# A change to a kernel

A Trainium2 kernel in Tile. Each change is traced through the code before it is run; then its result is given, and at the end why.

## The inputs

From the reference program:

~~~python
D_MODEL = 1024
BATCH = 1
SEQ = 256
DEPTH = 2
CHUNK = 64
LRU_WIDTH = D_MODEL // 2
LRU_BLOCKS = 8
LRU_BLOCK_DIM = LRU_WIDTH // LRU_BLOCKS
CONV_WIDTH = 4
LRU_C = 8.0
SB_HEADS = 8
SB_HEAD_DIM = (D_MODEL - LRU_WIDTH) // SB_HEADS
SB_WIDTH = SB_HEADS * SB_HEAD_DIM
MIX_WIDTH = LRU_WIDTH + SB_WIDTH
IN_WIDTH = 2 * LRU_WIDTH + 3 * SB_WIDTH
Q_BLOCK = 128
D_FF = 3 * D_MODEL
N_EXPERTS = 8
TOP_K = 2
EXPERT_BLOCK = 256
N_DENSE = (DEPTH + 1) // 2
N_MOE = DEPTH // 2
NORM_EPS = 1e-6
kernel_name = 'hymba_rglru_stickbreaking_moe_trunk'
_drawn_inputs = setup_inputs
def setup_inputs(seed: int = 0) -> dict:
    key = jax.random.key(seed)
    ks = jax.random.split(key, 24)
    f32 = jnp.float32
    nrm = lambda k, shp, sc: jax.random.normal(k, shp, f32) * sc
    a0 = jax.random.uniform(ks[9], (DEPTH, LRU_WIDTH), f32, 0.9, 0.999)
    sig = a0 ** (1.0 / LRU_C)
    lru_lambda = jnp.log(sig) - jnp.log1p(-sig)
    return {
        'x': nrm(ks[0], (BATCH, SEQ, D_MODEL), 1.0),
        'mix_norm': 1.0 + nrm(ks[1], (DEPTH, D_MODEL), 0.01),
        'w_in': nrm(ks[2], (DEPTH, D_MODEL, IN_WIDTH), D_MODEL ** -0.5),
        'conv_w': nrm(ks[3], (DEPTH, CONV_WIDTH, LRU_WIDTH), CONV_WIDTH ** -0.5),
        'conv_b': nrm(ks[4], (DEPTH, LRU_WIDTH), 0.01),
        'w_rgate': nrm(ks[5], (DEPTH, LRU_BLOCKS, LRU_BLOCK_DIM, LRU_BLOCK_DIM), LRU_BLOCK_DIM ** -0.5),
        'b_rgate': nrm(ks[6], (DEPTH, LRU_BLOCKS, LRU_BLOCK_DIM), 0.01),
        'w_igate': nrm(ks[7], (DEPTH, LRU_BLOCKS, LRU_BLOCK_DIM, LRU_BLOCK_DIM), LRU_BLOCK_DIM ** -0.5),
        'b_igate': nrm(ks[8], (DEPTH, LRU_BLOCKS, LRU_BLOCK_DIM), 0.01),
        'lru_lambda': lru_lambda,
        'lru_out_norm': 1.0 + nrm(ks[10], (DEPTH, LRU_WIDTH), 0.01),
        'sb_out_norm': 1.0 + nrm(ks[11], (DEPTH, SB_WIDTH), 0.01),
        'w_out': nrm(ks[12], (DEPTH, MIX_WIDTH, D_MODEL), MIX_WIDTH ** -0.5),
        'ffn_norm': 1.0 + nrm(ks[13], (DEPTH, D_MODEL), 0.01),
        'dense_w_gate': nrm(ks[14], (N_DENSE, D_MODEL, D_FF), D_MODEL ** -0.5),
        'dense_w_up': nrm(ks[15], (N_DENSE, D_MODEL, D_FF), D_MODEL ** -0.5),
        'dense_w_down': nrm(ks[16], (N_DENSE, D_FF, D_MODEL), D_FF ** -0.5),
        'router_w': nrm(ks[17], (N_MOE, D_MODEL, N_EXPERTS), D_MODEL ** -0.5),
        'moe_w_gate': nrm(ks[18], (N_MOE, N_EXPERTS, D_MODEL, D_FF), D_MODEL ** -0.5),
        'moe_w_up': nrm(ks[19], (N_MOE, N_EXPERTS, D_MODEL, D_FF), D_MODEL ** -0.5),
        'moe_w_down': nrm(ks[20], (N_MOE, N_EXPERTS, D_FF, D_MODEL), D_FF ** -0.5),
        'final_norm': 1.0 + nrm(ks[21], (D_MODEL,), 0.01),
    }
def setup_inputs(seed=0):
    import zlib
    import numpy as np
    out = dict(_drawn_inputs(seed))
    spreads = {}
    factors = {'mix_norm': 3.086,
     'b_rgate': 8.0,
     'b_igate': 8.0,
     'lru_out_norm': 6.894,
     'sb_out_norm': 7.732,
     'ffn_norm': 4.482,
     'final_norm': 5.49}
    for name, (base, spread) in spreads.items():
        noise = np.random.default_rng([zlib.crc32(name.encode()), seed]).standard_normal(out[name].shape)
        drawn = base * np.exp(spread * noise) if base else spread * noise
        out[name] = __import__('jax').numpy.asarray(drawn.astype(out[name].dtype))
    for name, factor in factors.items():
        out[name] = (out[name] * factor).astype(out[name].dtype)
    return out
~~~

## The kernel

This version passes the check below. Parts that the changes do not touch are left out, as marked.

~~~python
import math
import concourse.bass as bass
import concourse.tile as tile
from concourse import mybir
from concourse._compat import with_exitstack
F32 = mybir.dt.float32
F32R = mybir.dt.float32r
BF16 = mybir.dt.bfloat16
I32 = mybir.dt.int32
AF = mybir.ActivationFunctionType
OP = mybir.AluOpType
AX = mybir.AxisListType
PSUM = bass.MemoryType.PSUM
P = 128
D = 1024
KC = D // P
SEQ = 256
NB = SEQ // P
# ... lines 19 to 23 left out
FF = 3072
# ... lines 25 to 27 left out
E = 8
EPS = 1e-6
NEG = -1.0e30
RING = 8
# ... lines 32 to 34 left out
TILES = (3, 3, 3, 3, 3, 2, 2, 2)
PLACES = (0, 5, 1, 6, 2, 3, 7, 4)
FEW = TILES.index(2)
TT = max(TILES)
CAP = 32 * TT
QN = 4
QW = D // QN
ES = FF // D
@with_exitstack
def trunk(ctx, tc, x, mix_norm, w_in, conv_w, conv_b, w_rgate, b_rgate, w_igate, b_igate, lru_lambda,
# ... lines 45 to 47 left out
    ACT, DVE, POOL, PE = nc.scalar, nc.vector, nc.gpsimd, nc.tensor
    const = ctx.enter_context(tc.tile_pool(name="const", bufs=1))
    ring = ctx.enter_context(tc.tile_pool(name="ring", bufs=RING))
    wsp = tc.alloc_tile_pool(name="wsp", bufs=PIECES, side="right", reuse_waits="tile")
# ... lines 52 to 66 left out
    def slot_of_ring():
        pool = ring
        if more_ring:
            at = count[0] % (RING + sum(n for _, _, n in more_ring))
# ... lines 71 to 75 left out
    def load(blocks, between=None):
        t = slot_of_ring()
        at = 0
# ... lines 79 to 97 left out
    def piece(halves, i):
        r = halves[i // 2][:, i % 2 * 1024:(i % 2 + 1) * 1024]
        hi = wsp.tile([P, 1024], F32R, tag="whi", name="whi")
        lo = wsp.tile([P, 1024], F32R, tag="wlo", name="wlo")
        ACT.activation(hi, r, AF.Copy)
        DVE.tensor_tensor(lo, r, hi.bitcast(F32), op=OP.subtract)
        return hi, lo
    def piece_cols(halves, f):
        r = halves[f // 2].rearrange("p (k f) -> p k f", f=256)[:, :, f % 2 * P:(f % 2 + 1) * P]
        hi = wsp.tile([P, 1024], F32R, tag="whi", name="whi")
        lo = wsp.tile([P, 1024], F32R, tag="wlo", name="wlo")
# ... lines 109 to 113 left out
        PE.matmul(ps, sh, mh, start=start, stop=False)
        PE.matmul(ps, sh, ml, start=False, stop=False)
        PE.matmul(ps, sl, mh, start=False, stop=stop)
    tpool = tc.alloc_tile_pool(name="rows", bufs=1, side="right", reuse_waits="tile")
    setup = tc.alloc_tile_pool(name="setup", bufs=1, reuse_waits="tile")
    xs = [const.tile([P, D], F32, name=f"x{tb}") for tb in range(NB)]
# ... lines 120 to 136 left out
    row0, r0 = {}, 0
# ... lines 138 to 143 left out
    POOL.iota(jp, pattern=[[1, P]], base=0, channel_multiplier=-1)
    jq = setup.tile([P, P], I32, name="jq")
    POOL.iota(jq, pattern=[[1, P]], base=0, channel_multiplier=1)
    ident = const.tile([P, P], F32, name="ident")
    DVE.tensor_scalar(ident, jp, 0.0, None, op0=OP.is_equal)
# ... lines 149 to 162 left out
    DVE.tensor_scalar(identb, jp, 0.0, None, op0=OP.is_equal)
# ... lines 164 to 168 left out
    pt = bank_w("gt")
# ... lines 170 to 178 left out
    def vectors():
        pt = bank_w("vt")
# ... lines 181 to 186 left out
        DVE.tensor_tensor(ab, lam, neg, op=OP.min)
        DVE.tensor_scalar(neg, neg, 0.0, None, op0=OP.max)
        ACT.activation(ex, ab, AF.Exp)
        POOL.tensor_scalar(q, ex, 2.0, None, op0=OP.add)
        DVE.reciprocal(q, q)
        POOL.tensor_tensor(q, q, ex, op=OP.mult)
        POOL.tensor_tensor(q2, q, q, op=OP.mult)
# ... lines 194 to 197 left out
        POOL.tensor_tensor(acc, acc, q, op=OP.mult)
        POOL.tensor_scalar(acc, acc, 2.0, None, op0=OP.mult)
        POOL.tensor_tensor(acc, acc, neg, op=OP.add)
        POOL.tensor_scalar(spc, acc, 4.0, None, op0=OP.mult)
    def rstd_of(ss, n, name):
        r = const.tile([P, n], F32, tag="rstd", name=name, bufs=6)
        POOL.tensor_scalar(r, ss, EPS, None, op0=OP.add)
        POOL.tensor_tensor(r, r, half[:, :n], op=OP.pow)
        return r
    def rstd_of_halves(ss0, ss1):
        r = const.tile([P, 1], F32, tag="rstdf", name="rstdf", bufs=2)
        POOL.tensor_scalar(r, ss0, ss1, EPS, op0=OP.add, op1=OP.add)
        POOL.tensor_tensor(r, r, half[:, :1], op=OP.pow)
        return r
    def rstd_rows(tb, junk):
        ss = const.tile([P, 1], F32, tag="ss", name="ss", bufs=2)
        ACT.activation(junk, xs[tb], AF.Square, scale=1.0 / 32.0, accum_out=ss)
# ... lines 215 to 217 left out
        DVE.tensor_tensor(lo, src, hi.bitcast(F32), op=OP.subtract)
    def transposed(tb, hf, quarter=None):
        pt = bank_w("ht")
# ... lines 221 to 224 left out
    class Norm:
        def __init__(self, name, layer, pool):
            self.hi = pool.tile([P, KC, SEQ], F32R, tag="thi", name="hhi", bufs=2)
            self.lo = pool.tile([P, KC, SEQ], F32R, tag="tlo", name="hlo", bufs=2)
# ... lines 229 to 245 left out
    BLOCKS = [(tb, hf) for tb in range(NB) for hf in range(2)]
# ... lines 247 to 260 left out
    def mixer(layer, pool, norm, first, late):
        wi = w_in[layer]
        hhi, hlo, rs = norm.hi, norm.lo, norm.rs
# ... lines 264 to 272 left out
        for tb in range(NB):
            ps = bank_a("vps")
# ... lines 275 to 288 left out
        for tb in range(NB):
# ... lines 290 to 296 left out
        class Proj:
            def __init__(self, c0):
                self.raw = [load(b) for b in cols_by_half(wi, c0)]
            def chunk(self, f):
                hi, lo = piece_cols(self.raw, f)
# ... lines 302 to 314 left out
        def gates(c):
            ps = bank_w("gates")
# ... lines 317 to 337 left out
        yhi = norm.pool.tile([P, KC, SEQ], F32R, tag="thi", name="yhi", bufs=2)
        ylo = norm.pool.tile([P, KC, SEQ], F32R, tag="tlo", name="ylo", bufs=2)
# ... lines 340 to 363 left out
        def transposes(hd):
            pt = bank_w("wt")
# ... lines 366 to 373 left out
        def values(c):
            ps = bank_w("av")
# ... lines 376 to 381 left out
            ACT.activation(sq[:, c], ps[:, :SEQ], AF.Square, scale=inv)
            ACT.activation(yhi[:, CC + c], ps[:, :SEQ], AF.Copy, scale=gv)
            DVE.scalar_tensor_tensor(ylo[:, CC + c], ps[:, :SEQ], gv, yhi[:, CC + c].bitcast(F32),
                                     op0=OP.mult, op1=OP.subtract)
        sq = gi
        def stats(sq, name):
            pq = bank_w(name)
            for c in range(1, CC):
                POOL.tensor_tensor(sq[:, 0], sq[:, 0], sq[:, c], op=OP.add)
            for tb in range(NB):
                PE.matmul(pq[:, tb:tb + 1], sq[:, 0, tb * P:(tb + 1) * P], ones[:, 0:1], start=True, stop=True)
            ms = const.tile([P, NB], F32, tag="ms", name="ms", bufs=2)
            DVE.tensor_copy(ms, pq[:, :NB])
            return rstd_of(ms, NB, name)
        def lru_out(c, acc):
            g1, t = xp[:, c, 4:], th[:, c]
            DVE.tensor_tensor(g1, acc, rB, op=OP.mult)
            ACT.activation(t, g1, AF.Square)
            POOL.tensor_scalar(t, t, 0.044715, 1.0, op0=OP.mult, op1=OP.add)
            POOL.tensor_tensor(t, t, g1, op=OP.mult)
            ACT.activation(t, t, AF.Sigmoid, scale=2.0 * (2.0 / math.pi) ** 0.5)
            POOL.tensor_tensor(g1, g1, xc[:, c], op=OP.mult)
            DVE.tensor_tensor(g1, g1, t, op=OP.mult)
            gv = vec("gl", layer, c)
            ACT.activation(yhi[:, c], g1, AF.Copy, scale=gv)
            DVE.scalar_tensor_tensor(ylo[:, c], g1, gv, yhi[:, c].bitcast(F32), op0=OP.mult, op1=OP.subtract)
            ACT.activation(th[:, c], g1, AF.Square, scale=inv)
# ... lines 409 to 412 left out
        for c in range(CC):
            acc = pj.chunk(c)
            DVE.tensor_tensor(qT[:, c], acc[:, None, :].to_broadcast([P, 2, SEQ]), rM, op=OP.mult)
# ... lines 416 to 436 left out
        out_proj(1, out_pieces(layer, 1), yhi, ylo, r, None,
                 lambda tb: r.append(stats(gi, "rb") if tb == 0 else stats(th, "rl")))
        return yhi, ylo, r[1:]
# ... lines 440 to 442 left out
    def out_proj(grp, pcs, yhi, ylo, r, hook, before=None):
        def part(ps, tb, hf, i):
            k = grp * CC + i
            t = slice(tb * P, (tb + 1) * P)
            w = slice(hf * 512, (hf + 1) * 512)
            mm3(ps, yhi[:, k, t], ylo[:, k, t], pcs[i][0][:, w], pcs[i][1][:, w], i == 0, i == 3)
        def update(ps, tb, hf):
            w = slice(hf * 512, (hf + 1) * 512)
            DVE.scalar_tensor_tensor(xs[tb][:, w], ps, r[0][:, tb:tb + 1], xs[tb][:, w], op0=OP.mult, op1=OP.add)
        for tb in range(NB):
            for hfs in ((0, 1),) if hook is None or tb == 0 else ((0,), (1,)):
                pss = [bank_a("po") for _ in hfs]
                for i in range(4):
                    for hf, ps in zip(hfs, pss):
                        part(ps, tb, hf, i)
# ... lines 458 to 461 left out
                for hf, ps in zip(hfs, pss):
                    update(ps, tb, hf)
                    if hook:
                        hook(2 * tb + hf, 4)
    class Stream:
        def __init__(self, sources):
            self.sources, self.raw, self.n, self.ready = list(sources), [None, None], 0, []
        def take(self, n=1, ahead=PIECES - 2):
            if n == 1:
                ahead = min(ahead, max(2, (4 * len(self.sources) - self.n) // 4))
            while len(self.ready) < n + ahead and (self.n % 4 or self.n // 4 < len(self.sources)):
# ... lines 473 to 475 left out
                self.ready.append(piece(self.raw, self.n % 4))
# ... lines 477 to 481 left out
    def plan(jobs):
        yield "g", jobs[0], 0
        for at, job in enumerate(jobs):
            for s in range(NS):
# ... lines 486 to 490 left out
                elif at + 1 < len(jobs):
                    yield "g", jobs[at + 1], 0
                yield "last" if s + 1 == NS and at + 1 == len(jobs) else "d", job, s
    def ffn_slabs(jobs):
        for name, job, s in plan(jobs):
            if name in "gu":
                yield cols(job.wg if name == "g" else job.wu, s * FS)
            else:
                yield rows_by_half(job.wd, s * FS) if name == "last" and job.nt == 1 else rows(job.wd, s * FS)
    class Rows:
        def __init__(self, nt, wg, wu, wd, scales=None):
            self.nt, self.wg, self.wu, self.wd, self.scales = nt, wg, wu, wd, scales
    def swiglu(pool, jobs, extra, stream=None):
        pending = []
        def hooks(name, job, s, i):
            if (name == "g" or name == "d" and s == NS - 2 and job is jobs[-1]) and i == 1 and pending:
                turned.append(turn(*pending.pop(), name == "d"))
            extra(name, job, s, i)
        stream = stream or Stream(ffn_slabs(jobs))
        def up(job, s, name):
            ps = [bank_w(name) for _ in range(job.nt)]
            def part(i, n, p):
                for j in range(2):
                    k = i * 2 + j
                    t = slice(n * P, (n + 1) * P)
                    c = slice(j * 512, (j + 1) * 512)
                    mm3(ps[n], job.hi[:, k, t], job.lo[:, k, t], p[0][:, c], p[1][:, c], k == 0, k == KC - 1)
            if s == 0 and name == "g" and job.nt > 1:
                pcs = stream.take(4, PIECES - 4)
                for n in range(job.nt):
                    for i in range(4):
                        part(i, n, pcs[i])
                        hooks("first", job, n, i)
            else:
                for i in range(4):
# ... lines 526 to 528 left out
                    hooks(name, job, s, i)
            return ps
        def gate(job, s):
            acts = []
            for n, p in enumerate(up(job, s, "g")):
                a = pool.tile([P, FS], F32, tag="act", name="act", bufs=job.nt)
                ACT.activation(a, p, AF.Silu, scale=job.scales[n] if job.scales else 1.0)
                acts.append(a)
            return acts
        def turn(job, acts, spare):
            nt = job.nt
            if nt == 1 and spare:
                t = pool.tile([P, KC, P], F32R, tag="ehi", name="ahl", bufs=1)
# ... lines 542 to 545 left out
            for n in range(nt):
                pt = bank_w("at")
                for f in range(FC):
                    PE.transpose(pt[:, f * P:(f + 1) * P], acts[n][:, f * P:(f + 1) * P], ident)
                t = slice(n * P, (n + 1) * P)
                split_out(ahi[:, :, t], alo[:, :, t], pt.rearrange("p (k t) -> p k t", k=FC))
            return ahi, alo
        def down(job, s, last, ahi, alo):
# ... lines 554 to 556 left out
            def part(f, n, hf, p, q):
                t = slice(n * P, (n + 1) * P)
                c = slice(q * 512, (q + 1) * 512)
                mm3(job.accs[n][hf], ahi[:, f, t], alo[:, f, t], p[0][:, c], p[1][:, c],
                    s == 0 and f == 0, s == NS - 1 and f == FC - 1)
            if last and nt > 1:
                pcs = stream.take(4, PIECES - 4)
                for n in range(nt):
                    for hfs in ((0,), (1,)) if n else ((0, 1),):
                        for f in range(FC):
                            for hf in hfs:
                                part(f, n, hf, pcs[f], hf)
                                hooks("last", job, 2 * n + hf, f)
                        for hf in hfs:
                            hooks("last", job, 2 * n + hf, FC)
            elif last:
                for i in range(4):
# ... lines 574 to 576 left out
                    hooks("last", job, s, i)
            else:
                for f in range(FC):
# ... lines 580 to 583 left out
                    hooks("d", job, s, f)
        def times(job, acts, ups):
            for a, b, q in zip(acts, ups, range(job.nt)):
                if job.scales:
                    DVE.scalar_tensor_tensor(a, b, job.scales[q], a, op0=OP.mult, op1=OP.mult)
                else:
                    DVE.tensor_tensor(a, a, b, op=OP.mult)
        turned = []
        for name, job, s in plan(jobs):
            if name == "g":
                acts = gate(job, s)
            elif name == "u":
                times(job, acts, up(job, s, "u"))
                pending.append((job, acts))
            else:
                down(job, s, name == "last", *turned.pop(0))
    def dense(job, pool, stream, late, hook):
        def hooks(name, job, s, i):
            if name == "first" and s == 0 and i == 0:
                late()
            if name == "first" and s + 1 == NB and i == 3:
# ... lines 605 to 607 left out
            if name == "last":
                if i == FC:
                    tb, hf = BLOCKS[s]
                    w = slice(hf * 512, (hf + 1) * 512)
                    DVE.tensor_tensor(xs[tb][:, w], xs[tb][:, w], job.accs[tb][hf], op=OP.add)
                hook(s, i)
        swiglu(pool, [job], hooks, stream)
    class Route:
        def __init__(self, j, layer, pool, tpool, grow):
            self.grow, self.g, self.pool = grow, (lambda k: vec("ffn", layer, k)), pool
            scratch = tpool.tile([P, 2, CC, P], F32, tag="bd", name="scratch").rearrange("p a b c -> p (a b c)")
            square = lambda i: scratch[:, i * E * E:(i + 1) * E * E].rearrange("p (a b) -> p a b", b=E)
            self.rw, self.tie = (square(i) for i in range(2))
            self.cmp = scratch[:, 2 * E * E:4 * E * E].rearrange("p (s a b) -> p s a b", s=2, b=E)
            self.lT = [scratch[:E, 512 + tb * P:512 + (tb + 1) * P] for tb in range(NB)]
            POOL.dma_start(self.rw, router_w[j].rearrange("(k p) e -> p k e", p=P))
            POOL.iota(self.tie, pattern=[[-1, E], [1, E]], base=0, channel_multiplier=0,
# ... lines 625 to 632 left out
            self.hb = [pool.tile([P, 3, D], BF16, name="hb", bufs=2) for _ in range(NB)]
            self.hT = tpool.tile([P, NB, KC, P], F32, tag="thi", name="hT", bufs=2)
            self.h = tpool.tile([P, NB, D], F32, tag="tlo", name="hrow", bufs=2)
            self.ss = [const.tile([P, 4], F32, tag="ssf", name="ssf", bufs=2) for _ in range(NB)]
            self.rs, self.pl = [], []
# ... lines 638 to 640 left out
            POOL.iota(self.slot, pattern=[[1, P]], base=0, channel_multiplier=0, allow_small_or_imprecise_dtypes=True)
            self.pos = pool.tile([P, NB, E], F32, name="pos", bufs=1)
            self.steps = [pool.tile([P, E, E], F32, name=f"step{i}", bufs=1) for i in range(3)]
            for t, pattern in zip(self.steps, ([[1, E], [0, E]], [[0, E], [1, E]], [[-1, E], [1, E]])):
                POOL.iota(t, pattern=pattern, base=0, channel_multiplier=0, allow_small_or_imprecise_dtypes=True)
            DVE.tensor_scalar(self.steps[2], self.steps[2], 0.0, None, op0=OP.is_lt)
        def turn(self, tb, hf, quick=False):
            banks = [transposed(tb, hf, h) for h in (0, 1)] if quick else [transposed(tb, hf)]
            for n, chunks in enumerate(banks):
                for k, chunk in chunks:
                    if n:
                        DVE.tensor_scalar(self.hT[:, tb, k], chunk, self.g(k), None, op0=OP.mult)
                    else:
                        ACT.activation(self.hT[:, tb, k], chunk, AF.Copy, scale=self.g(k))
        def square(self, tb, hf):
            w = slice(hf * 512, (hf + 1) * 512)
            ACT.activation(self.hb[tb][:, 2, w], xs[tb][:, w], AF.Square, scale=1.0 / 32.0,
                           accum_out=self.ss[tb][:, hf:hf + 1])
            if hf:
                self.rs.append(rstd_of_halves(self.ss[tb][:, 0:1], self.ss[tb][:, 1:2]))
        def row(self, tb, lo, hi):
            for hf in range(lo // 512, (hi - 1) // 512 + 1):
                a, b = max(lo, hf * 512), min(hi, hf * 512 + 512)
                DVE.scalar_tensor_tensor(self.h[:, tb, a:b], xs[tb][:, a:b], self.rs[tb],
                                         self.grow[hf][:, a - hf * 512:b - hf * 512], op0=OP.mult, op1=OP.mult)
        def part(self, i, tb, lo, hi):
            ACT.activation(self.hb[tb][:, i, lo:hi], self.h[:, tb, lo:hi], AF.Copy)
        def left(self, i, tb, lo, hi):
            h = self.h[:, tb, lo:hi]
            DVE.tensor_tensor(h, h, self.hb[tb][:, i, lo:hi], op=OP.subtract)
        def logits(self, tb):
            pl = bank_w("logit")
            for k in range(KC):
                PE.matmul(pl[:E, :P], self.rw[:, k], self.hT[:, tb, k], start=(k == 0), stop=(k == KC - 1))
            DVE.tensor_copy(self.lT[tb], pl[:E, :P])
            self.pl.append(pl)
        def choose(self, tb, between=()):
            pl, lg, between = self.pl[tb], self.lg[:, tb], iter(between)
            PE.transpose(pl[:, SEQ:SEQ + E], self.lT[tb], ident[:E, :E])
            next(between, lambda: None)()
            DVE.tensor_copy(lg, pl[:, SEQ:SEQ + E])
            next(between, lambda: None)()
            cmp, rank = self.cmp, self.rank[:, tb]
            lj = lg[:, None, :].to_broadcast([P, E, E])
            le = lg[:, :, None].to_broadcast([P, E, E])
# ... lines 686 to 689 left out
            DVE.tensor_reduce(rank, cmp.rearrange("p s a b -> p a s b"), axis=AX.XY, op=OP.add)
# ... lines 691 to 693 left out
        def places(self):
            pos, selb = self.pos, self.selb
            pp = bank_w("pos")
            PE.matmul(pp[:, 0:E], self.tri, selb[:, 0], start=True, stop=True)
            PE.matmul(pp[:, E:2 * E], self.tri, selb[:, 1], start=True, stop=False)
            PE.matmul(pp[:, E:2 * E], self.onesb, selb[:, 0], start=False, stop=True)
            DVE.scalar_tensor_tensor(pos.rearrange("p b e -> p (b e)"), pp[:, :2 * E], 1.0,
                                     self.sel.rearrange("p b e -> p (b e)"), op0=OP.add, op1=OP.mult)
            DVE.tensor_scalar(pos, pos, -1.0, None, op0=OP.add)
        def one_hot(self, pos, e, n=TILES[0]):
            oh = self.pool.tile([P, NB, CAP], BF16, name="oh", bufs=2)[:, :, :32 * n]
            for tb in range(NB):
                DVE.tensor_scalar(oh[:, tb], self.slot[:, :32 * n], pos[:, tb, e:e + 1], None, op0=OP.is_equal)
            return oh
        def hook(self, n, i):
            if (n, i) == (0, 4):
                self.square(0, 0)
            if (n, i) == (1, 4):
                self.square(0, 1)
            if (n, i) == (2, 1):
                self.turn(0, 0)
            if (n, i) == (2, 2):
                self.turn(0, 1)
            if (n, i) == (2, 3):
                self.row(0, 0, D)
            if (n, i) == (2, 4):
                self.part(0, 0, 0, 512)
                self.part(0, 0, 512, D)
                self.square(1, 0)
            if (n, i) == (3, 0):
                self.logits(0)
                self.left(0, 0, 0, 512)
                self.left(0, 0, 512, D)
            if (n, i) == (3, 1):
                self.choose(0)
                self.part(1, 0, 0, D)
            if (n, i) == (3, 2):
                self.turn(1, 0)
        def late(self):
# ... lines 733 to 739 left out
            self.square(1, 1)
            self.left(1, 0, 0, D)
            self.turn(1, 1, True)
            self.part(2, 0, 0, D)
# ... lines 744 to 751 left out
            self.oh = self.one_hot(self.pos, 0)
            left(1, 2)
            left(1, 3)
    def moe(j, pool, psum, route):
        lg, sel, selb, hb, rs, pos = route.lg, route.sel, route.selb, route.hb, route.rs, route.pos
# ... lines 757 to 763 left out
        count, key, rank, limit, number = (small(n, (E,)) for n in ("count", "key", "rank", "limit", "number"))
        place, picked = small("place", (E, E)), small("picked", (E, E))
        both = small("both", (2, E, E))
        numberi = pool.tile([P, E], I32, name="numberi", bufs=1)
        spos, sgate = small("spos", (NB, E)), small("sgate", (NB, E))
        row, column, before = route.steps
        def pick(to, of):
            DVE.tensor_tensor(picked, place, of, op=OP.mult)
            DVE.tensor_reduce(to, picked, axis=AX.X, op=OP.add)
        def places():
            pc = bank("w", "count")
            PE.matmul(pc[:, :E], onesb, selb[:, 0], start=True, stop=False)
            PE.matmul(pc[:, :E], onesb, selb[:, 1], start=False, stop=True)
            DVE.tensor_copy(count, pc[:, :E])
            DVE.tensor_copy(key, count)
            DVE.tensor_scalar(key[:, 0:1], count[:, 0:1], float(2 * SEQ), None, op0=OP.add)
            other = key[:, None, :].to_broadcast([P, E, E])
            own = key[:, :, None].to_broadcast([P, E, E])
# ... lines 782 to 784 left out
            DVE.tensor_reduce(rank, both.rearrange("p s a b -> p a s b"), axis=AX.XY, op=OP.add)
            DVE.tensor_tensor(place, rank[:, None, :].to_broadcast([P, E, E]), row, op=OP.is_equal)
            pick(number, column)
            DVE.tensor_copy(numberi, number)
            for tb in range(NB):
                pick(spos[:, tb], pos[:, tb, None, :].to_broadcast([P, E, E]))
            DVE.tensor_scalar(limit, rank, FEW - 0.5, 32.0, op0=OP.is_gt, op1=OP.mult)
            DVE.tensor_scalar(limit, limit, -1.0, float(CAP), op0=OP.mult, op1=OP.add)
            DVE.tensor_tensor(key, count, limit, op=OP.subtract)
            DVE.tensor_reduce(most, key, axis=AX.X, op=OP.max)
            DVE.tensor_scalar(most, most, 0.0, None, op0=OP.max)
            DVE.tensor_copy(mosti, most)
        def gates():
            for tb in range(NB):
                DVE.tensor_scalar(lg[:, tb], lg[:, tb], rs[tb], None, op0=OP.mult)
            DVE.tensor_reduce(nmax, lg, axis=AX.X, op=OP.max)
            DVE.tensor_scalar(nmax, nmax, -1.0, None, op0=OP.mult)
            for tb in range(NB):
                ACT.activation(gate[:, tb], lg[:, tb], AF.Exp, bias=nmax[:, tb:tb + 1])
            DVE.tensor_tensor(gate, gate, sel, op=OP.mult)
            DVE.tensor_reduce(den, gate, axis=AX.X, op=OP.add)
            DVE.reciprocal(den, den)
            for tb in range(NB):
                DVE.tensor_scalar(gate[:, tb], gate[:, tb], den[:, tb:tb + 1], None, op0=OP.mult)
            for tb in range(NB):
                pick(sgate[:, tb], gate[:, tb, None, :].to_broadcast([P, E, E]))
        def bank(tag, name, shape=(P, 512), dtype=F32):
            return psum.tile(list(shape), dtype, tag=tag, name=name, bufs=2)
        def lots(tag, name, tiles):
            banks = [bank(tag, name) for _ in range((tiles + 1) // 2)]
            return banks, [banks[t // 2][:, t % 2 * QW:(t % 2 + 1) * QW] for t in range(tiles)]
        def tiles_of(banks, tiles):
            for n, b in enumerate(banks):
                w = min(2, tiles - 2 * n) * QW
                yield b[:, :w], slice(2 * n * QW, 2 * n * QW + w)
        class Expert:
            def __init__(self, n, weights, pos, gate, e):
                self.n, self.weights, self.pos, self.scales, self.e = n, weights, pos, gate, e
                self.banks, self.acts, self.turned = {}, {}, {}
            def source(self, name, s):
                if callable(self.weights):
                    self.weights = self.weights()
                w = self.weights["gud".index(name)]
# ... lines 828 to 853 stand in the diff
                for b, at in tiles_of(self.banks["g"][0], self.n):
                    ACT.activation(a[:, at], b, AF.Silu)
                self.acts[s] = a
            def times(self, s):
                a = self.acts[s]
                for b, at in tiles_of(self.banks["u"][0], self.n):
                    DVE.tensor_tensor(a[:, at], a[:, at], b, op=OP.mult)
            def turn(self, s):
                a = self.acts.pop(s)
                aT = pool.tile([P, TT, 2, QN, 32], F32, name="aT", bufs=2)
                flat = aT.rearrange("p t c q n -> p (t c q n)")
                n = 2 * self.n
                for b in range((n + 3) // 4):
                    m = min(4, n - 4 * b)
                    pt = bank("w", "at")
                    for x in range(m):
                        y = 4 * b + x
                        PE.transpose(pt[:, x * P:(x + 1) * P], a[:, y * P:(y + 1) * P], ident)
                    to = flat[:, 4 * b * P:(4 * b + m) * P]
                    if b % 2:
                        DVE.tensor_copy(to, pt[:, :m * P])
                    else:
                        ACT.activation(to, pt[:, :m * P], AF.Copy)
                self.turned[s] = aT
            def one_hot(self):
                self.oh = route.one_hot(self.pos, self.e, self.n)
            def gather(self, kq):
                c32 = 32 * self.n
                if kq == 0:
                    self.xT = pool.tile([P, KC * CAP], F32, name="xT", bufs=2)[:, :KC * c32].rearrange(
                        "p (k t) -> p k t", k=KC)
                pt = bank("w", "gat")
                for k in range(4):
                    n = 0
                    for tb in range(NB):
                        for i in range(3):
                            c = (kq * 4 + k) * P
                            PE.matmul(pt[:, k * c32:(k + 1) * c32], hb[tb][:, i, c:c + P], self.oh[:, tb],
                                      start=(n == 0), stop=(n == 5))
                            n += 1
                to = self.xT[:, kq * 4:kq * 4 + 4].rearrange("p k t -> p (k t)")
                if kq:
                    DVE.tensor_copy(to, pt[:, :4 * c32])
                else:
                    ACT.activation(to, pt[:, :4 * c32], AF.Copy)
            def turn_one_hot(self, exact=False):
                self.exact, kind, c32 = exact, F32 if exact else F32R, 32 * self.n
                self.ohT = pool.tile([CAP, NB, P], kind, tag="ohT", name="ohTx" if exact else "ohT", bufs=1)[:c32]
                pt = bank("w", "oht", (CAP, NB, P), BF16)[:c32]
                for tb in range(NB):
# ... lines 904 to 913 stand in the diff
                    ps, to = self.banks["d"][1][t][q * 32:(q + 1) * 32], slice(t * 32, (t + 1) * 32)
                    if self.exact:
                        if (q + t) % 2:
                            DVE.tensor_copy(self.y[to, w], ps)
                        else:
                            ACT.activation(self.y[to, w], ps, AF.Copy)
                    else:
                        ACT.activation(self.yhi[to, w], ps, AF.Copy)
                        DVE.tensor_tensor(self.ylo[to, w], ps, self.yhi[to, w].bitcast(F32), op=OP.subtract)
            def scatter(self, tb, lo, hi):
                w, ps = slice(lo, hi), bank("w", "sc")[:, :hi - lo]
                if self.exact:
                    PE.matmul(ps, self.ohT[:, tb], self.y[:, w], start=True, stop=True)
                else:
                    PE.matmul(ps, self.ohT[:, tb], self.yhi[:, w], start=True, stop=False)
# ... lines 929 to 958 stand in the diff
                for s in range(ES):
                    if s + 1 < ES:
                        yield "u", job, s
                        yield "g", job, s + 1
                        if s + 2 == ES:
                            yield "u", job, s + 1
                    elif at + 1 < len(jobs):
# ... lines 966 to 972 stand in the diff
                if i == 1 and waiting and (name == "g" or name == "d" and s == ES - 2 and after is None):
                    done, n = waiting.pop(0)
                    done.turn(n)
                if name == "u" and s == ES - 1:
# ... lines 977 to 983 stand in the diff
                    places()
                if name == "u" and s == 0 and i == 0 and at == 0 and whole:
# ... lines 986 to 999 stand in the diff
                    job.times(s)
                    waiting.append((job, s))
                elif s == ES - 1 and job is not jobs[-1]:
# ... lines 1003 to 1018 stand in the diff
        def in_place(r):
            return lambda: weights(nc.values_load(numberi[0:1, r:r + 1], engines=(mybir.EngineType.SP,),
                                                  min_val=0, max_val=E - 1))
        jobs = [Expert(TILES[r], in_place(r) if r else [w[j, 0] for w in every], spos, sgate, r) for r in PLACES]
        jobs[0].oh = route.oh
        jobs[0].gather(0)
        jobs[0].gather(1)
        run(jobs, True)
# ... lines 1027 to 1033 stand in the diff
                        DVE.tensor_tensor(pos[:, tb], pos[:, tb], limit, op=OP.subtract)
                with tc.For_i(0, E) as e:
                    job = Expert(TT, weights(e), pos, gate, 0)
                    job.one_hot()
                    for kq in range(2):
                        job.gather(kq)
                    run([job], False)
                    DVE.tensor_scalar(pos[:, :, :1], pos[:, :, :1], -float(CAP), None, op0=OP.add)
                    for to in (pos, gate):
# ... lines 1043 to 1053 stand in the diff
        for tb in range(NB):
            for hf in range(2):
                norm.block(tb, hf)()
            first += [piece(first_slab, 2 * tb + i) for i in range(2)]
        for tb in range(NB):
            norm.stat(tb)
    vectors()
    load_gates(0)
    setup.release()
    first_pieces, late = lambda: first, lambda: None
    for layer in range(DEPTH):
        if layer % 2:
            grow = g_rows(ffn_norm[layer])
        with tc.tile_pool(name=f"mix{layer}", bufs=1, reuse_waits="tile") as pool:
            y = mixer(layer, pool, norm, first_pieces, late)
        if layer % 2:
            extra = tc.alloc_tile_pool(name="ringx", bufs=RING_MOE, reuse_waits="tile")
        with tc.tile_pool(name=f"ffn{layer}", bufs=1, reuse_waits="tile") as pool:
            if layer % 2 == 0:
                j = layer // 2
                norm = Norm("ffn", layer, tpool)
                job = Rows(NB, dense_w_gate[j], dense_w_up[j], dense_w_down[j], norm.rs)
                job.hi, job.lo = norm.hi, norm.lo
                stream = Stream(ffn_slabs([job]))
                hook, late = norm_hooks(norm, stream.start)
                pcs = out_pieces(layer, 0)
                order_as_written(True)
                out_proj(0, pcs, *y, hook)
                norm = Norm("mix", layer + 1, tpool)
                stream_v = Stream([cols(w_in[layer + 1], 4 * LW)])
                hook, late_v = norm_hooks(norm, stream_v.start)
                dense(job, pool, stream, late, hook)
                first_pieces, late = (lambda: stream_v.take(4)), late_v
            else:
                j = layer // 2
                route = Route(j, layer, pool, tpool, grow)
# ... lines 1090 to 1096 left out
                with (tc.tile_pool(name="ringy", bufs=RING_MOE2, reuse_waits="tile") as extra2,
                      tc.tile_pool(name="moe", bufs=1, reuse_waits="tile") as mpool,
                      tc.tile_pool(name="psumx", bufs=2, space=PSUM, reuse_waits="tile") as mpsum):
# ... lines 1100 to 1107 left out
_OUT = (1, SEQ, D)
# ... lines 1109 to 1123 left out
~~~

## The check

Each version is built for the chip and then run in the instruction-level simulator with its race detector on. The run must end, and the outputs must be finite and agree with the reference within bounds. A version can fail by a data race, a semaphore race, a deadlock, NaN or inf, wrong values, a read of memory that it has not written, or a refusal by the build. The simulator fills memory that was never written with NaN and refuses most reads of bytes that still belong to an earlier tile. Tile gives a tile its slot at its first write; tiles of one tag take their slots in the order in which the code first writes them, while other ready work may be reordered; a deadlock over slots is found when the kernel is built.

## Change 1, to the kernel above

~~~diff
--- before.py
+++ after.py
@@ -828,26 +828,26 @@
                 if name == "d":
                     return w[s * D:(s + 1) * D, :].rearrange("(k p) f -> p k f", p=P)
                 return w[:, s * D:(s + 1) * D].rearrange("(k p) f -> p k f", p=P)
-            def product(self, name, s, hooks):
+            def product(self, name, s, hooks, by_tile=False):
                 if name != "d" or s == 0:
                     self.banks[name] = lots(name, name, self.n)
                 outs = self.banks[name][1]
                 for i in range(4):
                     w = load([self.source(name, s)[:, 2 * i:2 * i + 2]])
-                    for kk in range(2):
+                    steps = [(kk, t) for kk in range(2) for t in range(self.n)]
+                    for kk, t in sorted(steps, key=lambda step: step[1]) if by_tile and i == 3 else steps:
                         k = 2 * i + kk
                         first = k == 0 and (name != "d" or s == 0)
                         last = k == KC - 1 and (name != "d" or s == ES - 1)
-                        for t in range(self.n):
-                            if name == "d":
-                                sh = self.turned[s][:, t, kk, i]
-                            else:
-                                sh = self.xT[:, k, t * 32:(t + 1) * 32]
-                            for q in range(QN):
-                                PE.matmul(outs[t][q * 32:(q + 1) * 32], sh,
-                                          w[:, kk * D + q * QW:kk * D + (q + 1) * QW],
-                                          start=first and t % 2 == 0,
-                                          stop=last and (t % 2 == 1 or t == self.n - 1))
+                        if name == "d":
+                            sh = self.turned[s][:, t, kk, i]
+                        else:
+                            sh = self.xT[:, k, t * 32:(t + 1) * 32]
+                        for q in range(QN):
+                            PE.matmul(outs[t][q * 32:(q + 1) * 32], sh,
+                                      w[:, kk * D + q * QW:kk * D + (q + 1) * QW],
+                                      start=first and t % 2 == 0,
+                                      stop=last and (t % 2 == 1 or t == self.n - 1))
                     hooks(name, self, s, i)
             def gate(self, s):
                 a = pool.tile([P, TT * QW], F32, name="act", bufs=2)
@@ -904,10 +904,10 @@
                     PE.transpose(pt[:, tb], self.oh[:, tb], identb)
                 DVE.tensor_copy(self.ohT, pt)
                 if exact:
-                    self.y = pool.tile([CAP, D], F32, tag="yhi", name="yx", bufs=1)[:c32]
+                    self.y = pool.tile([P, D], F32, tag="yhi", name="yx", bufs=1)[:c32]
                 else:
-                    self.yhi = pool.tile([CAP, D], F32R, tag="yhi", name="yhi", bufs=1)[:c32]
-                    self.ylo = pool.tile([CAP, D], F32R, name="ylo", bufs=1)[:c32]
+                    self.yhi = pool.tile([P, D], F32R, tag="yhi", name="yhi", bufs=1)[:c32]
+                    self.ylo = pool.tile([P, D], F32R, tag="ylo", name="ylo", bufs=1)[:c32]
             def rows(self, q):
                 w = slice(q * QW, (q + 1) * QW)
                 for t in range(self.n):
@@ -929,30 +929,95 @@
                     PE.matmul(ps, self.ohT[:, tb], self.ylo[:, w], start=False, stop=True)
                 DVE.scalar_tensor_tensor(xs[tb][:, w], ps, self.scales[:, tb, self.e:self.e + 1], xs[tb][:, w],
                                          op0=OP.mult, op1=OP.add)
-        THIRDS = ((0, 512), (512, 768), (768, 1024))
+            def spread(self):
+                og = pool.tile([P, D], F32, tag="ylo", name="og", bufs=1)[:, :NB * self.n * P]
+                og = og.rearrange("p (b t q n) -> p b t q n", b=NB, t=self.n, q=QN)
+                self.ohT = pool.tile([P, KC * CAP], F32, tag="xT", name="ogT", bufs=2)
+                for tb in range(NB):
+                    oh = self.oh[:, tb].rearrange("p (t n) -> p t n", n=32)
+                    DVE.tensor_scalar(og[:, tb], oh[:, :, None, :].to_broadcast([P, self.n, QN, 32]),
+                                      self.scales[:, tb, self.e:self.e + 1], None, op0=OP.mult)
+                for tb in range(NB):
+                    pt = bank("w", "ogt")
+                    for t in range(self.n):
+                        PE.transpose(pt[:, t * P:(t + 1) * P], og[:, tb, t].rearrange("p q n -> p (q n)"), ident)
+                    to = self.ohT[:, tb * TT * P:(tb * TT + self.n) * P]
+                    if tb:
+                        DVE.tensor_copy(to, pt[:, :self.n * P])
+                    else:
+                        ACT.activation(to, pt[:, :self.n * P], AF.Copy)
         class Final:
             def __init__(self):
                 self.grow = g_rows(final_norm)
                 ys = slot_of_ring()
                 self.ys = [ys[:, tb * D:(tb + 1) * D] for tb in range(NB)]
                 self.ss = [const.tile([P, 4], F32, tag="ssf", name="ssf", bufs=2) for _ in range(NB)]
-            def square(self, n, tb):
-                lo, hi = THIRDS[n]
-                ss, x, y = self.ss[tb], xs[tb], self.ys[tb]
-                ACT.activation(y[:, 512:512 + hi - lo], x[:, lo:hi], AF.Square, scale=1.0 / 32.0,
-                               accum_out=ss[:, n:n + 1])
-                if n == 0:
-                    POOL.tensor_tensor(y[:, :512], x[:, :512], self.grow[0], op=OP.mult)
-                if n == 1:
-                    POOL.tensor_tensor(ss[:, 0:1], ss[:, 0:1], ss[:, 1:2], op=OP.add)
-            def finish(self):
-                rs = [rstd_of_halves(ss[:, 0:1], ss[:, 2:3]) for ss in self.ss]
+            def carry(self, q):
+                if q == 0:
+                    self.banks = [bank(tag, "xf") for tag in "gguu"]
                 for tb in range(NB):
-                    y0, y1 = self.ys[tb][:, :512], self.ys[tb][:, 512:]
-                    ACT.activation(y0, y0, AF.Copy, scale=rs[tb])
-                    DVE.scalar_tensor_tensor(y1, xs[tb][:, 512:], rs[tb], self.grow[1], op0=OP.mult, op1=OP.mult)
-                    nc.sync.dma_start(out[0, tb * P:(tb + 1) * P, :512], y0)
-                    nc.sync.dma_start(out[0, tb * P:(tb + 1) * P, 512:], y1)
+                    PE.matmul(self.quarter(tb, q), ident, xs[tb][:, q * QW:(q + 1) * QW], start=tb == 0, stop=False)
+            def quarter(self, tb, q):
+                return self.banks[q][:, tb * QW:(tb + 1) * QW]
+            def scatter(self, job):
+                y = pool.tile([P, D], F32, tag="yhi", name="yl", bufs=1)
+                for t in range(job.n):
+                    to, ps = y[:, t * QW:(t + 1) * QW], job.banks["d"][1][t]
+                    if t % 2:
+                        DVE.tensor_copy(to, ps)
+                    else:
+                        ACT.activation(to, ps, AF.Copy)
+                for t in range(job.n):
+                    for tb in range(NB):
+                        for q in range(QN):
+                            lot, at = slice(q * 32, (q + 1) * 32), (tb * TT + t) * P
+                            PE.matmul(self.quarter(tb, q), job.ohT[lot, at:at + P], y[lot, t * QW:(t + 1) * QW],
+                                      start=False, stop=t == job.n - 1 and tb == NB - 1)
+            def store(self, tb, hf, engine):
+                w = slice(hf * 512, (hf + 1) * 512)
+                engine.dma_start(out[0, tb * P:(tb + 1) * P, w], self.ys[tb][:, w])
+            def of_banks(self):
+                ss, y = self.ss, [[self.ys[tb][:, q * QW:(q + 1) * QW] for q in range(QN)] for tb in range(NB)]
+                grow = [self.grow[q // 2][:, q % 2 * QW:(q % 2 + 1) * QW] for q in range(QN)]
+                bn = pool.tile([P, QN * 6 + 2], F32, name="bn", bufs=1)
+                for q in range(QN):
+                    ACT.activation(y[0][q], self.quarter(0, q), AF.Square, scale=1.0 / 32.0,
+                                   accum_out=ss[0][:, q:q + 1])
+                for q in range(QN):
+                    DVE.bn_stats(bn[:, q * 6:(q + 1) * 6], self.quarter(1, q))
+                mean, var = (bn[:, i:i + 1] for i in (QN * 6, QN * 6 + 1))
+                DVE.bn_aggr(bn[:, QN * 6:], bn[:, :QN * 6])
+                DVE.scalar_tensor_tensor(ss[1][:, 0:1], mean, mean, var, op0=OP.mult, op1=OP.add)
+                r1 = rstd_of(ss[1][:, 0:1], 1, "rs")
+                POOL.tensor_scalar(ss[0][:, 0:1], ss[0][:, 0:1], ss[0][:, 1:2], ss[0][:, 2:3], op0=OP.add, op1=OP.add)
+                r0 = rstd_of_halves(ss[0][:, 0:1], ss[0][:, 3:4])
+                for q in range(3):
+                    DVE.tensor_tensor(y[0][q], self.quarter(0, q), grow[q], op=OP.mult)
+                for q in range(QN):
+                    DVE.scalar_tensor_tensor(y[1][q], self.quarter(1, q), r1, grow[q], op0=OP.mult, op1=OP.mult)
+                    if q % 2:
+                        self.store(1, q // 2, nc.sync)
+                for q in range(3):
+                    ACT.activation(y[0][q], y[0][q], AF.Copy, scale=r0)
+                    if q % 2:
+                        self.store(0, q // 2, ACT)
+                DVE.scalar_tensor_tensor(y[0][3], self.quarter(0, 3), r0, grow[3], op0=OP.mult, op1=OP.mult)
+                self.store(0, 1, ACT)
+                for q in range(QN):
+                    DVE.tensor_copy(xs[1][:, q * QW:(q + 1) * QW], self.quarter(1, q))
+                    ACT.activation(xs[0][:, q * QW:(q + 1) * QW], self.quarter(0, q), AF.Copy)
+            def of_rows(self):
+                for tb in range(NB):
+                    for hf in range(2):
+                        w = slice(hf * 512, (hf + 1) * 512)
+                        ACT.activation(self.ys[tb][:, w], xs[tb][:, w], AF.Square, scale=1.0 / 32.0,
+                                       accum_out=self.ss[tb][:, hf:hf + 1])
+                    r = rstd_of_halves(self.ss[tb][:, 0:1], self.ss[tb][:, 1:2])
+                    for hf in range(2):
+                        w = slice(hf * 512, (hf + 1) * 512)
+                        DVE.scalar_tensor_tensor(self.ys[tb][:, w], xs[tb][:, w], r, self.grow[hf],
+                                                 op0=OP.mult, op1=OP.mult)
+                        self.store(tb, hf, nc.sync)
         def order(jobs):
             yield "g", jobs[0], 0
             for at, job in enumerate(jobs):
@@ -966,7 +1031,7 @@
                         yield "g", jobs[at + 1], 0
                     yield "d", job, s
         def run(jobs, whole):
-            waiting = []
+            waiting, finals = [], []
             def hooks(name, job, s, i):
                 at = jobs.index(job)
                 after = jobs[at + 1] if at + 1 < len(jobs) else None
@@ -977,7 +1042,12 @@
                     if i == 0 and after:
                         after.one_hot()
                     if i == 2:
-                        job.turn_one_hot(after is None)
+                        if whole and after is None:
+                            job.spread()
+                        else:
+                            job.turn_one_hot(after is None)
+                if name == "d" and s == ES - 1 and after is None and whole:
+                    finals[0].carry(i)
                 if name == "d" and s == ES - 2 and after and i in (1, 2):
                     after.gather(i - 1)
                 if name == "g" and s == 0 and i == 0 and at == 0 and whole:
@@ -986,14 +1056,14 @@
                     gates()
                 if name == "u" and s == 0 and at > 0:
                     jobs[at - 1].scatter(i // 2, i % 2 * 512, i % 2 * 512 + 512)
-            final = None
             for name, job, s in order(jobs):
-                if name == "d" and s == ES - 1 and job is jobs[-1] and whole:
-                    final = Final()
+                closing = name == "d" and s == ES - 1 and job is jobs[-1] and whole
+                if closing:
+                    finals.append(Final())
                 if name == "d" and s not in job.turned:
                     done, n = waiting.pop(0)
                     done.turn(n)
-                job.product(name, s, hooks)
+                job.product(name, s, hooks, closing)
                 if name == "g":
                     job.gate(s)
                 elif name == "u":
@@ -1003,16 +1073,15 @@
                     for q in range(QN):
                         job.rows(q)
             job = jobs[-1]
-            for n, (lo, hi) in enumerate(THIRDS):
-                for q in range(lo // QW, hi // QW):
+            if whole:
+                finals[0].scatter(job)
+                finals[0].of_banks()
+            else:
+                for q in range(QN):
                     job.rows(q)
                 for tb in range(NB):
-                    job.scatter(tb, lo, hi)
-                if whole:
-                    for tb in range(NB):
-                        final.square(n, tb)
-            if whole:
-                final.finish()
+                    for hf in range(2):
+                        job.scatter(tb, hf * 512, hf * 512 + 512)
         every = (moe_w_gate, moe_w_up, moe_w_down)
         def weights(e):
             return [w[j][bass.ds(e, 1)].rearrange("o d f -> (o d) f") for w in every]
@@ -1027,7 +1096,7 @@
         order_as_written(False)
         shift = pool.tile([P, NB, E], F32, name="shift", bufs=1)
         n_most = nc.values_load(mosti[0:1, 0:1], min_val=0, max_val=SEQ)
-        for taken in range(0, SEQ - 32 * min(TILES), CAP):
+        def others(taken):
             with tc.If(n_most > taken):
                 if not taken:
                     for tb in range(NB):
@@ -1043,11 +1112,11 @@
                         DVE.tensor_copy(shift, to)
                         DVE.tensor_copy(to[:, :, :E - 1], shift[:, :, 1:])
                         DVE.tensor_copy(to[:, :, E - 1:], shift[:, :, :1])
-                final = Final()
-                for n in range(3):
-                    for tb in range(NB):
-                        final.square(n, tb)
-                final.finish()
+                if taken + CAP < SEQ - 32 * min(TILES):
+                    others(taken + CAP)
+                if not taken:
+                    Final().of_rows()
+        others(0)
     norm = Norm("mix", 0, tpool)
     first = []
     with tc.manual_schedule(engines={mybir.EngineType.DVE, mybir.EngineType.Activation}):
~~~

### Trace

**Step 1. The hunks.**
- `product`: new `by_tile`; at `i == 3` the (kk, t) steps are sorted by t. PSUM tag "d".
- `turn_one_hot`: `yx`, `yhi`, `ylo` go from [CAP, D] to [P, D]; explicit tag "ylo".
- `spread` (new): `og` on tag "ylo", `ogT` on tag "xT", two "w" banks.
- `Final`: `carry` (banks "g","g","u","u"), `scatter` (`yl` on tag "yhi", K=32 matmuls), `of_banks` (`bn`, `ss`, stores from SP and ACT, copy back to `xs`), `of_rows`.
- `run`: `finals` list, calls of `spread` and `carry`, new tail.
- Overflow loop becomes recursive `others`, with a nested `tc.If`.

**Step 2. The last job.** `PLACES[-1] = 4` and `TILES[4] = 3`, so n = 3, e = 4. With ES = 3 its order is g0, u0, g1, d0, u1, g2, u2, d1, d2. `lots` gives two banks per name; tags g, u, d, w at two banks each make 8, and no PSUM tag is added.

**Step 3. `by_tile`.** At i = 3 the steps are (0,0),(1,0),(0,1),(1,1),(0,2),(1,2), so k runs 6,7 per tile. Is a `start` displaced? `first` needs k == 0 and s == 0, and `closing` has s = 2, so none is set. `stop` falls on t=1,k=7 and t=2,k=7, the last writes of each bank. The sums are unchanged.

**Step 4. Slots of `spread`** (u2, i = 2).
- "ylo", one slot: the holder is the previous job's `ylo`, last read in `jobs[at - 1].scatter`, at this job's u0, earlier in code.
- "xT", two slots: one holds the current `xT`, still read at u2, i = 3. The other held the previous job's, finished at its u2; `after.gather` does not run for the last job. `ogT` takes that one, so no cycle forms.
- [CAP, D] and [P, D] cost 4096 bytes per partition alike. `bn` adds 104 bytes before padding.

**Step 5. Contents of `spread`.** `og` has 2·3·128 = 768 ≤ 1024 columns. `og[token, tb, t, q, n] = oh[token, tb, t*32+n] * sgate[token, tb, 4]`, repeated over q; `sgate` is written by `gates()` in the first job. Each transpose turns [128 tokens, (q n) = 128] into `pt[:, t*128:]`, 384 ≤ 512 columns, fp32 with fp32 `ident`. `to` covers 0:384 for tb=0 and 384:768 for tb=1, and `KC * CAP` = 768. All of `ogT` is written before its reads.

**Step 6. `carry`.** `finals.append(Final())` precedes `job.product`, so `finals[0]` exists at i = 0; the loop path is excluded by `whole`. Are the g and u slots free? The g2 banks were read by `gate(2)` and the u2 banks by `times(2)`, both earlier. First writes come in the order q = 0..3, the order of allocation. Is `xs` final except for this job? The previous job's four scatters ran at u0.

Bank q: tb=0 writes columns 0:256 with `start`, tb=1 writes 256:512 without. The Trainium skill, page "PSUM — Partial Sum Buffer", says the first matmul clears the bits of the whole bank on the quadrants it writes, that a later unflagged matmul overwrites where bits are clear, and that groups sharing a bank and a quadrant need disjoint columns. M = 128 covers all four quadrants and the columns are disjoint, so tb=1 overwrites and sets its bits.

**Step 7. `Final.scatter`.** `outs[t][q*32+n, f]` holds slot t*32+n, feature q*256+f. `y[:, t*256:]` copies all 128 partitions, columns 0:768. Its slot "yhi" was freed by the same u0 scatter.

Trips: t=0,tb=0,q=0 has lhsT `ohT[0:32, 0:128]`, rhs `y[0:32, 0:256]`. t=1,tb=1,q=2 has `at` = 512, `ohT[64:96, 512:640]`, `y[64:96, 256:512]`. t=2,tb=1,q=3 has `ohT[96:128, 640:768]`, `y[96:128, 512:768]`, with stop. Both operands start on the same partition, one of 0/32/64/96, which "TensorE: Matmul & The Clock Gate" in the Trainium skill lists as the tile positions. Bits are set from `carry`, so each adds gate·y to x.

Do different row tiles write one bank? `quarter` returns `self.banks[q]` and `lot` uses the same q, so each row tile has its own PSUM tile. The full-height `carry` writes precede the d2 tail that produces `y`, on which these matmuls depend.

**Step 8. Two engines on one bank.** ACT reads d tile 0 while DVE reads d tile 1 of one bank; in `of_banks` ACT reads `quarter(0,q)` and DVE `quarter(1,q)`. Each pair lies inside one `bank()` tile, and Tile serialises same-bank pairs of two engines within a tile. None of this sits in a critical section.

**Step 9. Values in `of_banks`.** tb=0: four `accum_out` columns each hold Σ(x/32)²; POOL adds columns 1 and 2 to column 0, and `rstd_of_halves` adds column 3 and EPS, giving Σx²/1024. tb=1: four `bn_stats` over equal counts of 256 fill `bn[:, 0:24]`, `bn_aggr` fills 24:26, and mean·mean + var is the mean square; only `ss[1][:, 0:1]` is read. The Trainium skill does not say the `bn_stats` record width; 6 in and 2 out is used consistently across the slices.

`y[0][0..2]` become x·grow then ·r0, `y[0][3]` gets both at once. Store (0,0) is issued after q=1 and covers quarters 0,1; store (0,1) follows quarters 2 and 3. Stores (1,0) and (1,1) follow q=1 and q=3. Each DVE instruction has at most one PSUM input, POOL touches SBUF only (`ss`, `r`, `half`), and plain DMAs from ACT are legal. Tags: "ssf" and "rstdf" holders from `route` ended at `square`, `row` and `gates`; "rstd" has six slots. The body of `g_rows` is left out.

**Step 10. `others`.** The old range gave taken = 0, 96. `others(0)` recurses since 96 < 192; `others(96)` stops since 192 < 192 is false. `n_most > 96` implies `n_most > 0`, so nesting keeps the cases, and `of_rows` runs once after both. Does the overflow path see the last job? The closing copies write all eight quarters back to `xs`. In the loop, `rows(0..3)` fill `self.y` before four 512-wide scatters. `of_rows` writes `ss` columns 0,1 before reading them. Its rewrite of `out` lies in an `If` block, scheduled as a unit not interleaved with the earlier stores, and dependences on `out` are traced by Tile. The removed `square`, `finish` and `THIRDS` carried no waits other than data dependences, and no printed line still names them.

**Step 11. Weighing.** No slot cycle, unwritten read or wrong sum was found. The riskiest new access is the K=32 accumulation into the carried banks; it is closed by `start=tb == 0` in `carry` and by `self.banks[q]` matching `lot`. Remaining doubt concerns the builder's handling of the row tile at partition 96, `bn_aggr` and the nested `If`, which the printed lines do not decide. The version is expected to pass.

Verdict before the run: it passes the check (chance of passing: 80 in 100).

### Result

The version passed the check. It also gave the right result on a Trainium2 chip.

## Why change 1 passed

A near version failed with a data race:

~~~text
PsumBankConflict: PSUM bank conflict (core 0): PE WRITE(xf_11873) and the earlier PE WRITE(xf_11873) both use PSUM bank 5, partitions 0-31, and nothing orders them: the earlier instruction is PE instruction #9305 and engine PE is only synchronized with PE instructions through #9293. PSUM collision: two Tensor Engine matmuls from different row tiles (stationary operands at SBUF partitions 32 and 0, tiling mode 32x128) write the same PSUM bank quadrant (partitions 0-127 and 0-127) without ordering. The PE array runs different row tiles of one tiling mode concurrently; on trn2 this is NRT error 1004 (PSUM_COLLISION) at 4 or more fp32 columns per matmul and silently wrong sums at 1-2 columns.
[cut]
~~~

From that version to this one (the hunks that bear on the fault; one other is left out):

~~~diff
--- before.py
+++ after.py
@@ -953,9 +953,11 @@
                 self.ys = [ys[:, tb * D:(tb + 1) * D] for tb in range(NB)]
                 self.ss = [const.tile([P, 4], F32, tag="ssf", name="ssf", bufs=2) for _ in range(NB)]
-            def carry(self, n):
-                if n == 0:
+            def carry(self, q):
+                if q == 0:
                     self.banks = [bank(tag, "xf") for tag in "gguu"]
-                tb, hf = BLOCKS[n]
-                PE.matmul(self.banks[n], ident, xs[tb][:, hf * 512:(hf + 1) * 512], start=True, stop=False)
+                for tb in range(NB):
+                    PE.matmul(self.quarter(tb, q), ident, xs[tb][:, q * QW:(q + 1) * QW], start=tb == 0, stop=False)
+            def quarter(self, tb, q):
+                return self.banks[q][:, tb * QW:(tb + 1) * QW]
             def scatter(self, job):
                 y = pool.tile([P, D], F32, tag="yhi", name="yl", bufs=1)
@@ -967,41 +969,42 @@
                         ACT.activation(to, ps, AF.Copy)
                 for t in range(job.n):
-                    for turn in range(2):
-                        for q in (0, 2, 1, 3):
-                            tb = (q + turn) % 2
+                    for tb in range(NB):
+                        for q in range(QN):
                             lot, at = slice(q * 32, (q + 1) * 32), (tb * TT + t) * P
-                            PE.matmul(self.banks[2 * tb + q // 2][:, q % 2 * QW:(q % 2 + 1) * QW],
-                                      job.ohT[lot, at:at + P], y[lot, t * QW:(t + 1) * QW],
-                                      start=False, stop=t == job.n - 1 and turn == 1)
-            def store(self, tb, hf, y, engine):
+                            PE.matmul(self.quarter(tb, q), job.ohT[lot, at:at + P], y[lot, t * QW:(t + 1) * QW],
+                                      start=False, stop=t == job.n - 1 and tb == NB - 1)
+            def store(self, tb, hf, engine):
                 w = slice(hf * 512, (hf + 1) * 512)
-                engine.dma_start(out[0, tb * P:(tb + 1) * P, w], y)
+                engine.dma_start(out[0, tb * P:(tb + 1) * P, w], self.ys[tb][:, w])
             def of_banks(self):
-                banks, ss = self.banks, self.ss
-                y = [[self.ys[tb][:, hf * 512:(hf + 1) * 512] for hf in range(2)] for tb in range(NB)]
-                bn = const.tile([P, 16], F32, name="bn")
-                for hf in range(2):
-                    ACT.activation(y[0][hf], banks[hf], AF.Square, scale=1.0 / 32.0, accum_out=ss[0][:, hf:hf + 1])
-                for hf in range(2):
-                    DVE.bn_stats(bn[:, hf * 6:(hf + 1) * 6], banks[2 + hf])
-                DVE.bn_aggr(bn[:, 12:14], bn[:, :12])
-                DVE.scalar_tensor_tensor(ss[1][:, 0:1], bn[:, 12:13], bn[:, 12:13], bn[:, 13:14],
-                                         op0=OP.mult, op1=OP.add)
+                ss, y = self.ss, [[self.ys[tb][:, q * QW:(q + 1) * QW] for q in range(QN)] for tb in range(NB)]
+                grow = [self.grow[q // 2][:, q % 2 * QW:(q % 2 + 1) * QW] for q in range(QN)]
+                bn = pool.tile([P, QN * 6 + 2], F32, name="bn", bufs=1)
+                for q in range(QN):
+                    ACT.activation(y[0][q], self.quarter(0, q), AF.Square, scale=1.0 / 32.0,
+                                   accum_out=ss[0][:, q:q + 1])
+                for q in range(QN):
+                    DVE.bn_stats(bn[:, q * 6:(q + 1) * 6], self.quarter(1, q))
+                mean, var = (bn[:, i:i + 1] for i in (QN * 6, QN * 6 + 1))
+                DVE.bn_aggr(bn[:, QN * 6:], bn[:, :QN * 6])
+                DVE.scalar_tensor_tensor(ss[1][:, 0:1], mean, mean, var, op0=OP.mult, op1=OP.add)
                 r1 = rstd_of(ss[1][:, 0:1], 1, "rs")
-                r0 = rstd_of_halves(ss[0][:, 0:1], ss[0][:, 1:2])
-                DVE.tensor_tensor(y[0][0], banks[0], self.grow[0], op=OP.mult)
-                for hf in range(2):
-                    DVE.scalar_tensor_tensor(y[1][hf], banks[2 + hf], r1, self.grow[hf], op0=OP.mult, op1=OP.mult)
-                    self.store(1, hf, y[1][hf], nc.sync)
-                ACT.activation(y[0][0], y[0][0], AF.Copy, scale=r0)
-                self.store(0, 0, y[0][0], ACT)
-                DVE.scalar_tensor_tensor(y[0][1], banks[1], r0, self.grow[1], op0=OP.mult, op1=OP.mult)
-                self.store(0, 1, y[0][1], ACT)
-                for n, (tb, hf) in enumerate(BLOCKS):
-                    w = slice(hf * 512, (hf + 1) * 512)
-                    if tb:
-                        DVE.tensor_copy(xs[tb][:, w], banks[n])
-                    else:
-                        ACT.activation(xs[tb][:, w], banks[n], AF.Copy)
+                POOL.tensor_scalar(ss[0][:, 0:1], ss[0][:, 0:1], ss[0][:, 1:2], ss[0][:, 2:3], op0=OP.add, op1=OP.add)
+                r0 = rstd_of_halves(ss[0][:, 0:1], ss[0][:, 3:4])
+                for q in range(3):
+                    DVE.tensor_tensor(y[0][q], self.quarter(0, q), grow[q], op=OP.mult)
+                for q in range(QN):
+                    DVE.scalar_tensor_tensor(y[1][q], self.quarter(1, q), r1, grow[q], op0=OP.mult, op1=OP.mult)
+                    if q % 2:
+                        self.store(1, q // 2, nc.sync)
+                for q in range(3):
+                    ACT.activation(y[0][q], y[0][q], AF.Copy, scale=r0)
+                    if q % 2:
+                        self.store(0, q // 2, ACT)
+                DVE.scalar_tensor_tensor(y[0][3], self.quarter(0, 3), r0, grow[3], op0=OP.mult, op1=OP.mult)
+                self.store(0, 1, ACT)
+                for q in range(QN):
+                    DVE.tensor_copy(xs[1][:, q * QW:(q + 1) * QW], self.quarter(1, q))
+                    ACT.activation(xs[0][:, q * QW:(q + 1) * QW], self.quarter(0, q), AF.Copy)
             def of_rows(self):
                 for tb in range(NB):
~~~

The place most open to failure is `Final.scatter`. Its matmuls contract over 32 partitions, `job.ohT[lot, at:at + P]` with `lot = slice(q * 32, (q + 1) * 32)`, so each q is its own row tile, and each writes all 128 output partitions. The Trainium skill, page "PSUM — Partial Sum Buffer", says different row tiles cannot use one bank at once and that software must keep them apart; the message agrees with it.

The line that keeps this right is `return self.banks[q][:, tb * QW:(tb + 1) * QW]`. The bank index is the same q as `lot`, so in `scatter` a bank receives one row tile only, and the two token blocks share it by columns.

The near version wrote `self.banks[2 * tb + q // 2]`. There q = 0 and q = 1 (partitions 0 and 32) share banks 0 and 2, and q = 2 and q = 3 share banks 1 and 3. The message names two `xf` writes with stationary operands at partitions 32 and 0, that is, q = 1 against q = 0 in one of the two banks they share; it does not say whether that is `self.banks[0]` or `self.banks[2]`.

The new layout needs `start=tb == 0` in `carry`; a second `start` would clear tb = 0's bits (not run).

The trace in hindsight. Step 7 decided it: `quarter` indexes `self.banks[q]` with the same q as `lot`, the line whose absence the near version's message shows. Step 6 closed the shared-bank flags. One remark of step 7 is false for q = 3: `product` calls `hooks` after the matmuls of its i, so `carry(3)` comes after the d2 tail, and the copies into `y` do not order it before `scatter`. The pass does not need that remark: `carry` has a stationary operand of 128 partitions, while the message concerns different row tiles of one tiling mode, 32x128.

Step 9 rested on the left-out body of `g_rows` and on an assumed `bn_stats` width of 6 with 2 from `bn_aggr`; the passing build and the correct outputs, also on the chip, together settle both, and the outputs likewise the row tile at partition 96. The nested `If` is shown to build. The result does not show whether `n_most > taken` held for these inputs, so the values of step 10's `of_rows` path, and its claim that Tile orders the rewrite of `out`, remain unconfirmed.

To carry over. When a change adds matmuls whose operands are 32-partition slices, list for each PSUM bank the start partitions of the stationary operands that write it, and check that the bank index follows the slice index so that no bank receives two row tiles unordered.
